# A change to a kernel

A Trainium2 kernel in raw Bass. Each change is traced through the code before it is run; then its result is given, and at the end why.

## The inputs

From the reference program:

~~~python
D_MODEL = 1024
BATCH = 1
SEQ = 256
DEPTH = 1
CHUNK = 64
Q_BLOCK = 128
DSA_HEADS = 8
DSA_HEAD_DIM = D_MODEL // DSA_HEADS
IDX_HEADS = 8
IDX_DIM = 64
IDX_TOPK_MAX = 256
GLA_HEADS = 4
GLA_DK = D_MODEL // 2 // GLA_HEADS
GLA_DV = D_MODEL // GLA_HEADS
GATE_RANK = 16
GATE_TAU = 16.0
N_EXPERTS = 32
TOP_K = 4
D_FF = D_MODEL
SWIGLU_LIMIT = 7.0
SWIGLU_ALPHA = 1.702
EXPERT_BLOCK = 128
EPS = 1e-6
IN_SIZES = (DSA_HEADS * DSA_HEAD_DIM, DSA_HEADS * DSA_HEAD_DIM, DSA_HEADS * DSA_HEAD_DIM,
            IDX_HEADS * IDX_DIM, IDX_DIM, IDX_HEADS,
            GLA_HEADS * GLA_DK, GLA_HEADS * GLA_DK, GLA_HEADS * GLA_DV, GLA_HEADS * GLA_DV,
            GATE_RANK, D_MODEL, D_MODEL)
IN_WIDTH = sum(IN_SIZES)
kernel_name = 'hybrid_dsa_gla_moe_adaln_block'
_drawn_inputs = setup_inputs
def setup_inputs(seed: int = 0) -> dict:
    key = jax.random.key(seed)
    ks = jax.random.split(key, 24)
    D = D_MODEL
    def nrm(k, shape, scale):
        return jax.random.normal(k, shape, jnp.float32) * scale
    return {
        'x': nrm(ks[0], (BATCH, SEQ, D), 1.0),
        'c': nrm(ks[1], (BATCH, D), 1.0),
        'w_ada': nrm(ks[2], (DEPTH, D, 6 * D), D ** -0.5),
        'b_ada': nrm(ks[3], (DEPTH, 6 * D), 0.02),
        'norm1_g': 1.0 + nrm(ks[4], (DEPTH, D), 0.02),
        'w_in': nrm(ks[5], (DEPTH, D, IN_WIDTH), D ** -0.5),
        'w_gate_lr': nrm(ks[6], (DEPTH, GATE_RANK, GLA_HEADS * GLA_DK), GATE_RANK ** -0.5),
        'b_gate': nrm(ks[7], (DEPTH, GLA_HEADS * GLA_DK), 0.1),
        'gla_norm_g': 1.0 + nrm(ks[8], (DEPTH, GLA_DV), 0.02),
        'w_branch_a': nrm(ks[9], (DEPTH, DSA_HEADS * DSA_HEAD_DIM, D), (DSA_HEADS * DSA_HEAD_DIM) ** -0.5),
        'w_branch_b': nrm(ks[10], (DEPTH, GLA_HEADS * GLA_DV, D), (GLA_HEADS * GLA_DV) ** -0.5),
        'w_out': nrm(ks[11], (DEPTH, D, D), D ** -0.5),
        'norm2_g': 1.0 + nrm(ks[12], (DEPTH, D), 0.02),
        'router_w': nrm(ks[13], (DEPTH, D, N_EXPERTS), D ** -0.5),
        'router_b': nrm(ks[14], (DEPTH, N_EXPERTS), 0.01),
        'w_gate_up': nrm(ks[15], (DEPTH, N_EXPERTS, D, 2 * D_FF), D ** -0.5),
        'b_gate_up': nrm(ks[16], (DEPTH, N_EXPERTS, 2 * D_FF), 0.02),
        'w_down': nrm(ks[17], (DEPTH, N_EXPERTS, D_FF, D), D_FF ** -0.5),
        'b_down': nrm(ks[18], (DEPTH, N_EXPERTS, D), 0.02),
        'final_g': 1.0 + nrm(ks[19], (D,), 0.02),
    }
def setup_inputs(seed=0):
    import zlib
    import numpy as np
    out = dict(_drawn_inputs(seed))
    spreads = {}
    factors = {'gla_norm_g': 3.889,
     'b_gate_up': 6.732,
     'b_down': 8.0,
     'final_g': 7.897,
     'router_b': 3.764}
    for name, (base, spread) in spreads.items():
        noise = np.random.default_rng([zlib.crc32(name.encode()), seed]).standard_normal(out[name].shape)
        drawn = base * np.exp(spread * noise) if base else spread * noise
        out[name] = __import__('jax').numpy.asarray(drawn.astype(out[name].dtype))
    for name, factor in factors.items():
        out[name] = (out[name] * factor).astype(out[name].dtype)
    return out
~~~

## The kernel

This version passes the check below. Parts that the changes do not touch are left out, as marked.

~~~python
from contextlib import ExitStack
import concourse.bass as bass
from concourse import mybir
F32 = mybir.dt.float32
I32 = mybir.dt.int32
BF16 = mybir.dt.bfloat16
ALU = mybir.AluOpType
ACT = mybir.ActivationFunctionType
AX = mybir.AxisListType
ds = bass.ds
P = 128
CHUNK = 64
# ... lines 13 to 15 left out
TOP_K = 4
LIMIT = 7.0
# ... lines 18 to 21 left out
SLOTS = 32
GROUPS = 4
# ... lines 24 to 57 left out
def hybrid_block(nc, x, c, w_ada, b_ada, norm1_g, w_in, w_gate_lr, b_gate, gla_norm_g, w_branch_a, w_branch_b, w_out,
                 norm2_g, router_w, router_b, w_gate_up, b_gate_up, w_down, b_down, final_g, out):
    _, T, D = x.shape
    TT, KT = T // P, D // P
    H = D // P
    IH = 8
    GH = 4
    DV = D // GH
    NCH = T // CHUNK
    RANK = w_gate_lr.shape[1]
    E = w_gate_up.shape[1]
    MAXB = E + T * TOP_K // SLOTS
    NT = MAXB + 2
    MINB = T * TOP_K // SLOTS
    NP2 = 4
    assert TT == 2 and KT == 8 and D // GH // 2 == P and w_gate_lr.shape[2] == GH * P and E == 32
    sizes = dict(qa=D, ka=D, va=D, qi=IH * IDX_DIM, ki=IDX_DIM, wi=IH, qb=GH * P, kb=GH * P, vb=D, gb=D, lr=RANK, ga=D, gm=D)
    col, at = {}, 0
    for name, n in sizes.items():
        col[name] = at
        at += n
    def columns(w, a, n):
        return w[0, :, a:a + n].rearrange("(k p) n -> p k n", p=P)
    def piece_source(kind, i):
        w = {"ada": w_ada, "wa": w_branch_a, "wb": w_branch_b, "wo": w_out}.get(kind, w_in)
        return columns(w, col.get(kind, 0) + 512 * i, 512)
    with ExitStack() as ctx:
        KB = 1024
        base = 16512
        def sb(name, at_kb, shape, dt=F32):
            return nc.alloc_sbuf_tensor_at(name, shape, dt, offset=base + int(at_kb * KB))
        def sem(name):
            return ctx.enter_context(nc.semaphore(name))
# ... lines 91 to 97 stand in the diff
        qe = sb("qe", 76, [P, GH, T])
        ke = sb("ke", 80, [P, GH, T])
        kd = sb("kd", 84, [P, GH, T])
        kdt = sb("kdt", 88, [P, TT, GH * P])
        S = [None, sb("S1", 72, [P, GH * DV]), sb("S2", 84, [P, GH * DV]), sb("S3", 92, [P, GH * DV])]
        z = sb("z", 84, [P, GH * T])
        wiT = sb("wiT", 88, [IH, T])
        softp = sb("softp", 88, [P, GH * T])
        reset = sb("reset", 92, [P, GH * T])
# ... lines 107 to 109 left out
        xs = sb("xs", 104, [P, TT, D])
        hT = sb("hT", 112, [P, KT, T])
        h2 = sb("h2", 112, [P, TT, D])
        modp = [sb(f"modp{i}", 120 + 2 * i, [P, 512]) for i in range(4)]
        qaT = sb("qaT", 120, [P, H, T])
        gaT = sb("gaT", 120, [P, KT, T])
        junk = sb("junk", 120, [P, D])
        kaT = sb("kaT", 128, [P, H, T])
        gmT = sb("gmT", 128, [P, KT, T])
        va = sb("va", 136, [P, TT, D])
        mergedT = sb("mergedT", 136, [P, KT, T])
        yb = sb("yb", 144, [P, TT, D])
        bgu = sb("bgu", 144, [3 * E, 2 * D])
        xn = sb("xn", 152, [P, TT, D])
        rel = [sb(f"rel{i}", 152 + 2 * i, [P, 512]) for i in range(2)]
        ojunk = sb("ojunk", 166, [P, DV])
        yaT = sb("yaT", 152, [P, H, T])
        ybT = sb("ybT", 160, [P, KT, T])
        h2T = sb("h2T", 160, [P, KT, T])
        wgl = sb("wgl", 160, [RANK, GH * P])
        wsm = sb("wsm", 162, [P, KT, P])
        lrT = sb("lrT", 167, [RANK, T])
        prob = [sb(f"prob{i}", 168 + 2 * i, [P, 512]) for i in range(4)]
        probT = [sb(f"probT{i}", 176 + 2 * i, [P, 512]) for i in range(4)]
# ... lines 134 to 140 stand in the diff
        keep = [sb("keep0", 188.5, [P, P]), sb("keep1", 189, [P, T])]
        modq = [sb(f"modq{i}", 184 + 2 * i, [P, 512]) for i in range(2)]
        tmp = sb("tmp", 188, [P, 512])
        fgb = sb("fgb", 190, [P, D])
        ident = sb("ident", 194, [P, P])
# ... lines 146 to 148 left out
        before = sb("before", 195.5, [P, P])
        silc = sb("silc", 196, [P, KT, 32])
        gng = sb("gng", 200.75, [P, DV])
        wr = sb("wr", 201.75, [P, KT, E])
        rb = sb("rb", 202.75, [1, E])
        m_at = [203.0]
        def small(name, shape, dt=F32):
            n = 1
            for s in shape[1:]:
                n *= s
            t = sb(name, m_at[0], shape, dt)
# ... lines 160 to 173 stand in the diff
        mx = small("mx", [P, 24])
        nmx = small("nmx", [P, 24])
        esum = small("esum", [P, 24])
# ... lines 177 to 198 left out
        steps8 = small("steps8", [P, T // SLOTS])
        over = sb("over", 188.25, [P, E, T // SLOTS])
# ... lines 201 to 205 left out
        table_used = small("table_used", [1, E], I32)
# ... lines 207 to 209 left out
        of_block = small("of_block", [3 * E, NT])
        primer = small("primer", [P, 14])
        usedf = small("usedf", [1, E])
# ... lines 213 to 233 stand in the diff
        tile_full = sem("tile_full")
# ... lines 235 to 242 stand in the diff
        gain1_ready = sem("gain1_ready")
        csig_ready, silc_ready, xss_ready, xvar_ready, xroot_ready, xn_ready = (
            sem(n) for n in ("csig_ready", "silc_ready", "xss_ready", "xvar_ready", "xroot_ready", "xn_ready"))
        softp_ready, gsum_ready, gexp_ready, gdiff_ready, gdec_ready, kd_ready = (
            sem(n) for n in ("softp_ready", "gsum_ready", "gexp_ready", "gdiff_ready", "gdec_ready", "kd_ready"))
        rel_used, at_masked, s_ready = sem("rel_used"), sem("at_masked"), sem("s_ready")
        nmx_ready, exp_ready, prob_ready, gsig_ready = sem("nmx_ready"), sem("exp_ready"), sem("prob_ready"), sem("gsig_ready")
        oss_ready, ovar_ready, oroot_ready, yb_ready = (sem(n) for n in ("oss_ready", "ovar_ready", "oroot_ready", "yb_ready"))
        merged_ready, x2_ready, x2ss_ready, x2var_ready, x2root_ready, h2_ready = (
            sem(n) for n in ("merged_ready", "x2_ready", "x2ss_ready", "x2var_ready", "x2root_ready", "h2_ready"))
        eofc_ready = sem("eofc_ready")
        rneg_ready, rexp_ready, chosen_ready, wts_ready, tables_ready = (
            sem(n) for n in ("rneg_ready", "rexp_ready", "chosen_ready", "wts_ready", "tables_ready"))
        gu_in = [sem(f"gu_in{j}") for j in range(4)]
        dn_in = [sem(f"dn_in{j}") for j in range(4)]
# ... lines 258 to 269 stand in the diff
        iota_ready, add_done, last_full = sem("iota_ready"), sem("add_done"), sem("last_full")
        fss_ready, fvar_ready, froot_ready, fin_ready, stored = (
            sem(n) for n in ("fss_ready", "fvar_ready", "froot_ready", "fin_ready", "stored"))
        def tile(name):
            return bank[NUMBER[name] % 8]
        def wait_tile(eng, name):
            eng.wait_ge(tile_full, NUMBER[name] + 1)
        def wait_out(eng, name):
            eng.wait_ge(out_act if TAKER[name] == "A" else out_dve, OUT_COUNT[name])
        class Steps:
            def __init__(self, eng, own):
                self.eng, self.own, self.count, self.last = eng, own, {}, None
            def __call__(self, ins, signal=None):
# ... lines 283 to 285 left out
                self.last = (signal, self.count[signal.name])
            def settle(self):
                self.eng.wait_ge(*self.last)
# ... lines 289 to 308 stand in the diff
            for q in range(4):
# ... lines 310 to 326 stand in the diff
            sp.wait_ge(stored, 16 * TT)
        @block.gpsimd
        def _(pool):
            step = Steps(pool, pool_step)
            step(nc.gpsimd.memset(ident[:], 0.0))
# ... lines 332 to 334 left out
            step(nc.gpsimd.iota(iota[:], [[1, SLOTS]], base=0, channel_multiplier=0, allow_small_or_imprecise_dtypes=True))
            step.settle()
            step(nc.gpsimd.affine_select(out=ident[:], in_=ident[:], compare_op=ALU.not_equal, fill=1.0, base=0,
                                         pattern=[[-1, P]], channel_multiplier=1))
            for q in range(4):
                v = stack[32 * q:32 * q + 32, :]
                step.settle()
                step(nc.gpsimd.affine_select(out=v, in_=v, compare_op=ALU.not_equal, fill=1.0, base=0,
                                             pattern=[[-1, 32]], channel_multiplier=1))
            step.settle()
# ... lines 345 to 347 left out
            step.settle()
            step(nc.gpsimd.memset(reset[:].rearrange("p (c i) -> p c i", i=CHUNK)[:, :, 0:1], 0.0), consts_ready)
            wait_out(pool, "AT")
            for half in range(2):
                v = AT[64 * half:64 * half + 64, :].rearrange("p (c i) -> p c i", i=CHUNK)
                step(nc.gpsimd.affine_select(out=v, in_=v, compare_op=ALU.is_ge, fill=0.0, base=0,
                                             pattern=[[0, 2 * GH], [1, CHUNK]], channel_multiplier=-1), at_masked)
            wait_tile(pool, "ya3")
            pool.dma_start(sc2g[:], norm2_g[0:1, :].to_broadcast([P, D])).then_inc(g2_in, 16)
            for part, dst in ((2, gt1), (3, sh2), (5, gt2), (4, fgb)):
                pool.dma_start(dst[:], b_ada[0:1, part * D:(part + 1) * D].to_broadcast([P, D])).then_inc(brow_in, 16)
# ... lines 359 to 361 left out
            pool.dma_start(bd[:], b_down[0]).then_inc(bd_in, 16)
            wait_out(pool, "ab5")
            pool.dma_start(fgb[:], final_g.rearrange("(a n) -> a n", a=1).to_broadcast([P, D])).then_inc(fg_in, 16)
            step(nc.gpsimd.iota(steps8[:], [[SLOTS, T // SLOTS]], base=0, channel_multiplier=0,
                                allow_small_or_imprecise_dtypes=True))
            step.settle()
            step(nc.gpsimd.memset(steps8[:, 0:1], -1.0))
            for i in range(3):
                step(nc.gpsimd.iota(expert_no[E * i:E * (i + 1), :], [[0, 1]], base=0, channel_multiplier=1,
                                    allow_small_or_imprecise_dtypes=True))
# ... lines 372 to 392 stand in the diff
                    ins = A(o, i, f, **kw)
                    if n == len(ops) - 1:
# ... lines 395 to 402 stand in the diff
            act.wait_ge(xvar_ready, 1)
            step(A(root[:, 0:TT], sqe[:, 0:TT], ACT.Sqrt), xroot_ready)
            for i in range(4):
                take(f"ada{i}", (modp[i][:], tile(f"ada{i}")[:], ACT.Copy, {}))
# ... lines 407 to 409 left out
            take("small", (kiT[0:64, :], tile("small")[0:64, 0:T], ACT.Copy, {}),
                 (kiT[64:P, :], tile("small")[0:64, 0:T], ACT.Copy, {}),
                 (wiT[:], tile("small")[64:64 + IH, 0:T], ACT.Copy, dict(scale=float(IH) ** -0.5)),
                 (lrT[:], tile("small")[96:96 + RANK, 0:T], ACT.Copy, {}))
            for i in range(2):
# ... lines 415 to 421 stand in the diff
            step.settle()
            step(A(softp[:], z[:], ACT.Abs))
            step.settle()
            step(A(softp[:], softp[:], ACT.Exp, scale=-1.0))
            step.settle()
            step(A(softp[:], softp[:], ACT.Ln, bias=1.0), softp_ready)
            def take_qk(dst, kind, i):
                take(f"{kind}{i}", (dst[:, 2 * i:2 * i + 2, :].rearrange("p a b -> p (a b)"), tile(f"{kind}{i}")[:], ACT.Copy, {}))
            def take_rows(dst, kind, i):
                cc, t = divmod(i, TT)
                take(f"{kind}{i}", (dst[:, t, 512 * cc:512 * cc + 512], tile(f"{kind}{i}")[:], ACT.Copy, {}))
# ... lines 433 to 449 left out
            for t in range(TT):
                take(f"kdT{t}", (kdt[:, t, :], tile(f"kdT{t}")[:], ACT.Copy, {}))
            take("AT", (AT[:], tile("AT")[:], ACT.Copy, {}))
# ... lines 453 to 473 left out
            def take_ya(i):
                t, half = divmod(i, 2)
# ... lines 476 to 505 left out
            def take_T(dst, kind, i):
                t, half = divmod(i, 2)
# ... lines 508 to 528 left out
            step(A(warm[:, 0:1], ident[:, 0:1], ACT.Sqrt))
            for i in range(4):
                cc, t = divmod(i, TT)
                act.wait_ge(x2_ready, i + 1)
                step.settle()
# ... lines 534 to 538 left out
            step(A(warm[:, 1:2], ident[:, 0:1], ACT.Exp))
            for i in range(4):
                take_T(h2T, "hh", i)
            take("rp", (rpart[:], tile("rp")[:, 0:T], ACT.Copy, {}))
# ... lines 543 to 545 left out
            take("wt", (wT[:], tile("wt")[0:E, 0:T], ACT.Copy, {}))
            def take_gathered(count):
                act.wait_ge(gath_full, count)
                A(gx[:], turn_bank[:, 0:256], ACT.Copy).then_inc(gx_out, 1)
            def take_turned(count):
                act.wait_ge(gxT_full, count)
                A(xg[:].rearrange("p r s -> p (r s)"), xgT_bank[:, 0:256], ACT.Copy).then_inc(xg_out, 1)
            def gate_curve(count):
                act.wait_ge(gcl_ready, count)
                A(sig[:], gcl[:], ACT.Sigmoid, scale=ALPHA).then_inc(sig_ready, 1)
            def take_weights(count):
                act.wait_ge(selwT_full, count)
# ... lines 558 to 564 stand in the diff
            nb = act.value_load(table_n[0:1, 0:1], min_val=MINB, max_val=MAXB)
            take_gathered(2)
            gate_curve(1)
            take_turned(2)
            take_weights(1)
            with act.Fori(1, nb) as g:
                g1_ = act.snap(g + 1)
                g2_ = act.snap(g + 2)
# ... lines 573 to 577 left out
            take_rows_out(act.snap(nb + 1))
            step(A(warm[:, 0:1], ident[:, 0:1], ACT.Sqrt))
            for t in range(TT):
                act.wait_ge(add_done, t + 1)
                step(A(junk2[:], xs[:, t, :], ACT.Square, accum_out=sq[:, t:t + 1]), fss_ready)
                step.settle()
# ... lines 584 to 586 left out
        def _(dve):
            V = nc.vector
            step = Steps(dve, dve_step)
            def chain(ins, signal=None):
                step(ins, signal)
                step.settle()
            def inverse_root(n, count, seen, var_ready, root_ready, first=0):
                c_ = slice(first, first + n)
                dve.wait_ge(*seen)
                chain(V.tensor_scalar(sqe[:, c_], sq[:, c_], 1.0 / count, EPS, ALU.mult, ALU.add), var_ready)
                dve.wait_ge(root_ready, 1 if n > 1 else first + 1)
                chain(V.reciprocal(rt_a[:, c_], root[:, c_]))
                chain(V.tensor_tensor(rt_b[:, c_], rt_a[:, c_], rt_a[:, c_], ALU.mult))
                chain(V.tensor_tensor(rt_b[:, c_], rt_b[:, c_], sqe[:, c_], ALU.mult))
# ... lines 601 to 613 stand in the diff
            chain(V.tensor_tensor(gain1[:, 0:4], tile("colA")[:, KT:KT + 4], bcol[:, KT:KT + 4], ALU.add), out_dve)
            chain(V.tensor_tensor(gain1[:, 0:4], gain1[:, 0:4], g1[:, 0:4], ALU.mult))
            def take_xT(i):
                t, half = divmod(i, 2)
                wait_tile(dve, f"xT{i}")
                for j in range(4):
                    k = 4 * half + j
                    step(V.tensor_scalar(hT[:, k, t * P:(t + 1) * P], tile(f"xT{i}")[:, j * P:(j + 1) * P],
                                         gain1[:, k:k + 1], shift1[:, k:k + 1], ALU.mult, ALU.add), out_dve if j == 3 else None)
# ... lines 623 to 625 left out
            chain(V.tensor_tensor(gain1[:, 4:8], tile("colB")[:, 0:4], bcol[:, KT + 4:2 * KT], ALU.add), out_dve)
            chain(V.tensor_tensor(gain1[:, 4:8], gain1[:, 4:8], g1[:, 4:8], ALU.mult), gain1_ready)
# ... lines 628 to 631 left out
            chain(V.tensor_tensor_scan(G[:], reset[:], z[:], 0.0, ALU.mult, ALU.add))
            Gc = G[:].rearrange("p (c i) -> p c i", i=CHUNK)
            chain(V.tensor_copy(gsum[:].rearrange("p h n -> p (h n)").unsqueeze(2), Gc[:, :, CHUNK - 1:CHUNK]), gsum_ready)
            step(V.tensor_tensor(softp[:].rearrange("p (c i) -> p c i", i=CHUNK),
                                 gsum[:].rearrange("p h n -> p (h n)").unsqueeze(2).to_broadcast([P, GH * NCH, CHUNK]), Gc,
# ... lines 637 to 724 left out
            dve.wait_ge(late_in, 48)
# ... lines 726 to 738 left out
            for i in range(4):
                t, half = divmod(i, 2)
# ... lines 741 to 836 left out
            chain(V.tensor_reduce(eofc[:], le[:], AX.X, ALU.add))
            step(V.tensor_copy(eofw[:], eofc[:].to_broadcast([NT, 3 * E])), eofc_ready)
            chain(V.tensor_tensor(cumx[:], cum[:], blocks[:], ALU.subtract))
            for t in range(TT):
                chain(V.scalar_tensor_tensor(slot_id[:, t, :], cumx[:], float(SLOTS), tile("rt")[:, t * E:(t + 1) * E],
                                             ALU.mult, ALU.add), out_dve if t == 1 else None)
                chain(V.scalar_tensor_tensor(slot_id[:, t, :], slot_id[:, t, :], 1.0, chosen[:, t, :], ALU.add, ALU.mult))
                chain(V.tensor_scalar(slot_id[:, t, :], slot_id[:, t, :], -1.0, None, ALU.add))
# ... lines 845 to 848 left out
            step(V.tensor_scalar(need_w[:], eof[:], 16.0, 16.0, ALU.mult, ALU.add))
            chain(V.tensor_scalar(usedf[:], cumx[0:1, :], 1.0, None, ALU.add))
            step(V.tensor_copy(table_w[:], need_w[:]))
            step(V.tensor_copy(table_used[:], usedf[:]))
            chain(V.tensor_copy(table_n[:], cum[0:1, E - 1:E]), tables_ready)
            def select(e):
                for t in range(TT):
                    ins = V.tensor_scalar(sel[:, t, :], iota[:], slot_id[:, t, ds(e, 1)], None, ALU.is_equal)
                ins.then_inc(sel_ready, 1)
            def select_weights(e, g):
                V.tensor_scalar(esel[:], ones[0:3 * E, 0:SLOTS], of_block[:, g], None, ALU.mult)
                for t in range(TT):
                    ins = V.tensor_scalar(selw[:, t, :, :], iota[:].unsqueeze(1).to_broadcast([P, GROUPS, SLOTS]),
                                          slot_id[:, t, ds(e, 1)], wts[:, t, ds(e, 1)], ALU.is_equal, ALU.mult)
                ins.then_inc(selw_ready, 1)
            def next_slots(count):
                V.tensor_scalar(iota[:], iota[:], float(SLOTS), None, ALU.add).then_inc(iota_ready, 1)
                dve.wait_ge(iota_ready, count)
# ... lines 867 to 877 stand in the diff
                step(V.memset(primer[:, n:n + 1], 0.0), s_)
            e0 = dve.value_load(table_e[0:1, 0:1], min_val=0, max_val=E - 1)
            e1 = dve.value_load(table_e[0:1, 1:2], min_val=0, max_val=E - 1)
            e2 = dve.value_load(table_e[0:1, 2:3], min_val=0, max_val=E - 1)
            select(e0)
            select_weights(e0, slice(0, 1))
# ... lines 884 to 889 left out
            select_weights(e1, slice(1, 2))
# ... lines 891 to 894 left out
            nb = dve.value_load(table_n[0:1, 0:1], min_val=MINB, max_val=MAXB)
            with dve.Fori(1, nb) as g:
                g1_ = dve.snap(g + 1)
                g2_ = dve.snap(g + 2)
                e_next = dve.value_load(table_e[0:1, ds(g + 1, 1)], min_val=0, max_val=E - 1)
                e_after = dve.value_load(table_e[0:1, ds(g + 2, 1)], min_val=0, max_val=E - 1)
                hidden(g2_, g1_)
                dve.wait_ge(selwT_full, g1_)
                select_weights(e_next, ds(g + 1, 1))
                dve.wait_ge(gath_full, g2_)
                dve.wait_ge(selw_ready, g2_)
# ... lines 906 to 912 stand in the diff
                chain(V.tensor_tensor(xs[:, t, :], xs[:, t, :], rowt[:].rearrange("p q n -> p (q n)"), ALU.add), add_done)
            inverse_root(TT, D, (fss_ready, TT), fvar_ready, froot_ready)
            dve.wait_ge(fg_in, 16)
            dve.wait_ge(gu_in[0], 16 * E)
# ... lines 917 to 919 left out
        def _(pe):
            M = nc.tensor.matmul
# ... lines 922 to 934 left out
            def modulation_part(name, a):
                w = arrived("ada", a)
                ps = begin(name)
                for r in range(2):
                    for q in range(4):
                        k = 4 * r + q
                        ins = M(ps[32 * q:32 * q + 32, :], silc[:, k, :], w[:, k, :], start=(r == 0), stop=(r == 1),
                                tile_position=(0, 32 * q))
                full(ins)
            def by_feature(kind, c, src):
                w = arrived(kind, c)
                for j in range(2):
                    ps = begin(f"{kind}{2 * c + j}")
                    for f in range(2):
                        for k in range(KT):
                            a = (2 * j + f) * P
                            ins = M(ps[:, f * T:(f + 1) * T], w[:, k, a:a + P], src[:, k, :], start=(k == 0), stop=(k == KT - 1))
                    full(ins)
            def by_token(kind, c, src):
                w = arrived(kind, c)
                for t in range(TT):
                    ps = begin(f"{kind}{2 * c + t}")
                    for k in range(KT):
                        ins = M(ps[:], src[:, k, t * P:(t + 1) * P], w[:, k, :], start=(k == 0), stop=(k == KT - 1))
                    full(ins)
            def transposes(name, src, t, half):
                ps = begin(name)
                for j in range(4):
                    a = (4 * half + j) * P
# ... lines 964 to 969 stand in the diff
                for f in range(4):
                    ins = M(ps[:, a + f:a + f + 1], modp[i][:, f * P:(f + 1) * P], inv32[:, 0:1], start=True, stop=True)
# ... lines 972 to 974 left out
            for i in range(4):
                t, half = divmod(i, 2)
                pe.wait_ge(xn_ready, t + 1)
                transposes(f"xT{i}", xn, t, half)
# ... lines 979 to 985 left out
            pe.wait_ge(wsm_in, 32)
            ps = begin("small")
            for k in range(KT):
# ... lines 989 to 993 left out
                ins = M(ps[:, 0:T], wsm[:, k, :], hT[:, k, :], start=(k == 0), stop=(k == KT - 1))
# ... lines 995 to 998 left out
            for t in range(TT):
                ins = M(ps[:, t * IH:(t + 1) * IH], wiT[:, t * P:(t + 1) * P], ident[0:IH, 0:IH], start=True, stop=True)
            full(ins)
            pe.wait_ge(wgl_in, 16)
# ... lines 1003 to 1079 left out
            def attend(i):
                ps = begin(f"ya{i}")
                t, half = divmod(i, 2)
# ... lines 1083 to 1088 left out
                else:
                    wait_out(pe, f"pt{3 + 2 * half}")
# ... lines 1091 to 1115 left out
            for i in range(4):
                t, half = divmod(i, 2)
# ... lines 1118 to 1139 left out
            for i in range(4):
                t, half = divmod(i, 2)
# ... lines 1142 to 1154 left out
            for i in range(4):
                t, half = divmod(i, 2)
                pe.wait_ge(h2_ready, i + 1)
# ... lines 1158 to 1160 left out
            pe.wait_ge(late_in, 48)
# ... lines 1162 to 1167 left out
            wait_out(pe, "rp")
# ... lines 1169 to 1184 left out
            for t in range(TT):
                ins = nc.tensor.transpose(ps[0:E, t * P:(t + 1) * P], wts[:, t, :], ident[:])
            full(ins)
            def gather():
                for t in range(TT):
                    for c in range(GROUPS):
                        ins = M(turn_bank[32 * c:32 * c + 32, 0:256], sel[:, t, :], h2[:, t, 256 * c:256 * c + 256],
                                start=(t == 0), stop=(t == TT - 1))
                ins.then_inc(gath_full, 1)
            def gather_transposes():
                for r in range(2):
                    ins = nc.tensor.transpose(xgT_bank[:, r * P:(r + 1) * P], gx[:].rearrange("p (i r) -> p r i", r=2)[:, r, :],
                                              ident[:])
                ins.then_inc(gxT_full, 1)
            def weight_transposes():
                for t in range(TT):
                    ins = nc.tensor.transpose(y_bank[:, t * P:(t + 1) * P], selw[:, t, :, :].rearrange("p a s -> p (a s)"), ident[:])
                ins.then_inc(selwT_full, 1)
            def hidden_transposes():
                for r in range(2):
                    ins = nc.tensor.transpose(turn_bank[:, r * P:(r + 1) * P], act_t[:].rearrange("p (i r) -> p r i", r=2)[:, r, :],
                                              ident[:])
                ins.then_inc(actT_full, 1)
            def gate_up(q, landed):
                pe.wait_ge(gu_in[q], landed)
                for r in range(2):
                    for c in range(GROUPS):
                        ins = M(hid_bank[32 * c:32 * c + 32, :], xg[:, r, 32 * q:32 * q + 32],
                                gu_slot[q][:, r, :, 256 * c:256 * c + 256], start=(q == 0 and r == 0), stop=(q == 3 and r == 1))
                ins.then_inc(gu_used[q] if q < 3 else gu_full, 1)
            def gate_up_bias():
                for c in range(GROUPS):
# ... lines 1217 to 1246 stand in the diff
            landed0 = pe.value_load(table_w[0:1, 0:1], min_val=16, max_val=16 * E)
            wait_out(pe, "te")
            pe.wait_ge(sel_ready, 1)
# ... lines 1250 to 1266 left out
            pe.wait_ge(act_ready, 1)
            hidden_transposes()
            with pe.Fori(1, nb) as g:
                g1_ = pe.snap(g + 1)
                g2_ = pe.snap(g + 2)
                landed = pe.value_load(table_w[0:1, ds(g, 1)], min_val=16, max_val=16 * E)
                landed_before = pe.value_load(table_w[0:1, ds(g - 1, 1)], min_val=16, max_val=16 * E)
                pe.wait_ge(xg_out, g1_)
                gate_up(0, landed)
                gate_up(1, landed)
# ... lines 1277 to 1280 left out
                down(landed_before)
                gate_up(2, landed)
                pe.wait_ge(selw_ready, g1_)
# ... lines 1284 to 1292 stand in the diff
            pe.wait_ge(actT_out, nb)
            pe.wait_ge(selw_out, nb)
# ... lines 1295 to 1301 stand in the diff
    import numpy as np
    import concourse.bacc as bacc
    from concourse.bass_utils import run_bass_kernel_spmd
# ... lines 1305 to 1314 left out
~~~

## The check

Each version is built for the chip and then run in the instruction-level simulator with its race detector on. The run must end, and the outputs must be finite and agree with the reference within bounds. A version can fail by a data race, a semaphore race, a deadlock, NaN or inf, wrong values, a read of memory that it has not written, or a refusal by the build. The simulator fills memory that was never written with NaN and refuses most reads of bytes that still belong to an earlier tile.

## Change 1, to the kernel above

~~~diff
--- before.py
+++ after.py
@@ -91,7 +91,7 @@
         piece = [sb(f"piece{i}", 16 * i, [P, KT, 512]) for i in range(NP2)]
         gu_slot = [sb(f"gu_slot{j}", 16 * j, [P, 2, 2, D]) for j in range(4)]
         dn_slot = [sb(f"dn_slot{j}", 64 + 8 * j, [P, 2, D]) for j in range(4)]
-        bd = sb("bd", 96, [E, D])
+        bd = sb("bd", 180, [E, D])
         bias3 = sb("bias3", 100, [3 * E, 2 * D], BF16)
         vb = sb("vb", 64, [P, TT, D])
         G = sb("G", 72, [P, GH * T])
@@ -134,7 +134,7 @@
         gt1 = sb("gt1", 168, [P, D])
         sc2g = sb("sc2g", 172, [P, D])
         sh2 = sb("sh2", 176, [P, D])
-        gt2 = sb("gt2", 180, [P, D])
+        gt2 = sb("gt2", 96, [P, D])
         score = [sb("score0", 184, [P, P]), sb("score1", 184.5, [P, T])]
         work = [[sb("work00", 185.5, [P, P]), sb("work01", 186, [P, P])],
                 [sb("work10", 186.5, [P, T]), sb("work11", 187.5, [P, T])]]
@@ -160,14 +160,13 @@
             m_at[0] += (n * 4 + 31) // 32 * 32 / KB
             assert base + m_at[0] * KB <= 229368
             return t
-        bcol = small("bcol", [P, 2 * KT])
-        ccol = small("ccol", [P, KT])
+        params = small("params", [P, 4 * KT + GH])
+        ccol, bcol = params[:, 0:KT], params[:, KT:3 * KT]
+        g1, bg = params[:, 3 * KT:4 * KT], params[:, 4 * KT:4 * KT + GH]
         csig = small("csig", [P, KT])
-        g1 = small("g1", [P, KT])
         gain1 = small("gain1", [P, KT])
         shift1 = small("shift1", [P, KT])
         wis = small("wis", [P, TT, IH])
-        bg = small("bg", [P, GH])
         gsum = small("gsum", [P, GH, NCH])
         decay = small("decay", [P, GH, NCH])
         top8 = [small(f"top8_{i}", [P, 8]) for i in range(2)]
@@ -213,21 +212,23 @@
         iota = small("iota", [P, SLOTS])
         warm = small("warm", [P, 2])
         rowt = sb("rowt", 176, [P, TT, 512])
-        gx = sb("gx", 128, [P, 256])
-        xg = sb("xg", 129, [P, 2, P])
-        gcl = sb("gcl", 130, [P, 256])
-        ucl = sb("ucl", 131, [P, 256])
-        sig = sb("sig", 132, [P, 256])
-        act_t = sb("act_t", 133, [P, 256])
-        actT = sb("actT", 134, [P, 2, P])
-        ysb = sb("ysb", 136, [P, 512])
-        sel = sb("sel", 144, [P, TT, SLOTS])
-        selw = sb("selw", 144.5, [P, TT, GROUPS, SLOTS])
-        selwT = sb("selwT", 145.5, [P, T])
-        wT = sb("wT", 147, [E, T])
-        esel = sb("esel", 148, [3 * E, SLOTS], BF16)
+        param_rows = sb("param_rows", 144, [4 * KT + GH, P])
+        gx = sb("gx", 120, [P, 256])
+        xg = sb("xg", 121, [P, 2, P])
+        sig = sb("sig", 122, [P, 256])
+        gcl = sb("gcl", 123, [P, 256])
+        act_t = sb("act_t", 124, [P, 256])
+        actT = sb("actT", 125, [P, 2, P])
+        ysb = sb("ysb", 126, [P, 256])
+        selwT = sb("selwT", 127, [P, T])
+        selw = sb("selw", 128, [P, TT, GROUPS, SLOTS])
+        sel = sb("sel", 129, [P, TT, SLOTS])
+        esel = sb("esel", 129.5, [3 * E, SLOTS], BF16)
+        wT = sb("wT", 130, [E, T])
         final = sb("final", 0, [P, TT, D])
-        junk2 = sb("junk2", 138, [P, D])
+        junk2 = sb("junk2", 136, [P, D])
+        gu_land = [sb(f"gu_land{q}", 136 + 16 * q, [P, 2, 2, D]) for q in range(2)]
+        dn_land = [sb(f"dn_land{q}", 168 + 8 * q, [P, 2, D]) for q in range(2)]
         bank = [ctx.enter_context(nc.psum_tensor(f"bank{i}", [P, 512], F32)) for i in range(8)]
         hid_bank, y_bank, turn_bank, xgT_bank = bank[4], bank[5], bank[6], bank[7]
         sum_bank = [[bank[0], bank[1]], [bank[2], bank[3]]]
@@ -235,8 +236,8 @@
         out_act = sem("out_act")
         out_dve = sem("out_dve")
         piece_in = [sem(f"piece_in{i}") for i in range(NP2)]
-        x_in, c_in, g1_in, bcol_in, wsm_in, wgl_in, misc_in, late_in = (
-            sem(n) for n in ("x_in", "c_in", "g1_in", "bcol_in", "wsm_in", "wgl_in", "misc_in", "late_in"))
+        x_in, wsm_in, wgl_in, late_in = (sem(n) for n in ("x_in", "wsm_in", "wgl_in", "late_in"))
+        param_in, param_full, param_out = (sem(n) for n in ("param_in", "param_full", "param_out"))
         g2_in, fg_in, brow_in = sem("g2_in"), sem("fg_in"), sem("brow_in")
         pool_step, dve_step, act_step = sem("pool_step"), sem("dve_step"), sem("act_step")
         consts_ready = sem("consts_ready")
@@ -258,12 +259,14 @@
         bgu_in, bd_in = sem("bgu_in"), sem("bd_in")
         gu_used = [sem(f"gu_used{j}") for j in range(3)]
         dn_used = [sem(f"dn_used{j}") for j in range(3)]
-        bias3_ready = sem("bias3_ready")
+        gu_near = [sem(f"gu_near{q}") for q in range(2)]
+        dn_near = [sem(f"dn_near{q}") for q in range(2)]
+        bias3_ready, bias_done = sem("bias3_ready"), sem("bias_done")
         sel_ready, gath_full, gx_out, gxT_full, xg_out = (
             sem(n) for n in ("sel_ready", "gath_full", "gx_out", "gxT_full", "xg_out"))
         selw_ready, selwT_full, selw_out = sem("selw_ready"), sem("selwT_full"), sem("selw_out")
-        gu_full, gcl_ready, ucl_ready, sig_ready, gs_ready, act_ready = (
-            sem(n) for n in ("gu_full", "gcl_ready", "ucl_ready", "sig_ready", "gs_ready", "act_ready"))
+        gu_full, gcl_ready, sig_ready, gs_ready, act_ready = (
+            sem(n) for n in ("gu_full", "gcl_ready", "sig_ready", "gs_ready", "act_ready"))
         actT_full, actT_out, y_full, y_out = (
             sem(n) for n in ("actT_full", "actT_out", "y_full", "y_out"))
         numbers_ready = sem("numbers_ready")
@@ -289,20 +292,35 @@
         block = ctx.enter_context(nc.Block())
         @block.sync
         def _(sp):
+            def gate_up_rows(e, q):
+                rows = slice(2 * P * q, 2 * P * (q + 1))
+                return (w_gate_up[0, e, rows, :].rearrange("(p r) n -> p (r n)", r=2) if isinstance(e, int) else
+                        w_gate_up[0, ds(e, 1), rows, :].rearrange("a (p r) n -> p (a r n)", r=2))
+            def down_rows(e, q):
+                rows = slice(2 * P * q, 2 * P * (q + 1))
+                return (w_down[0, e, rows, :].rearrange("(p r) n -> p (r n)", r=2) if isinstance(e, int) else
+                        w_down[0, ds(e, 1), rows, :].rearrange("a (p r) n -> p (a r n)", r=2))
             def load_gate_up(e, q):
-                rows = slice(2 * P * q, 2 * P * (q + 1))
-                sp.dma_start(gu_slot[q][:].rearrange("p r u n -> p (r u n)"),
-                             w_gate_up[0, e, rows, :].rearrange("(p r) n -> p (r n)", r=2) if isinstance(e, int) else
-                             w_gate_up[0, ds(e, 1), rows, :].rearrange("a (p r) n -> p (a r n)", r=2)).then_inc(gu_in[q], 16)
+                sp.dma_start(gu_slot[q][:].rearrange("p r u n -> p (r u n)"), gate_up_rows(e, q)).then_inc(gu_in[q], 16)
             def load_down(e, q):
-                rows = slice(2 * P * q, 2 * P * (q + 1))
-                sp.dma_start(dn_slot[q][:].rearrange("p r n -> p (r n)"),
-                             w_down[0, e, rows, :].rearrange("(p r) n -> p (r n)", r=2) if isinstance(e, int) else
-                             w_down[0, ds(e, 1), rows, :].rearrange("a (p r) n -> p (a r n)", r=2)).then_inc(dn_in[q], 16)
+                sp.dma_start(dn_slot[q][:].rearrange("p r n -> p (r n)"), down_rows(e, q)).then_inc(dn_in[q], 16)
+            def land_gate_up(e, q):
+                sp.dma_start(gu_land[q][:].rearrange("p r u n -> p (r u n)"), gate_up_rows(e, q)).then_inc(gu_near[q], 16)
+            def land_down(e, q):
+                sp.dma_start(dn_land[q][:].rearrange("p r n -> p (r n)"), down_rows(e, q)).then_inc(dn_near[q], 16)
             for n, (kind, i, last) in enumerate(PIECES):
                 if n >= NP2:
                     wait_tile(sp, PIECES[n - NP2][2])
                 sp.dma_start(piece[n % NP2][:], piece_source(kind, i)).then_inc(piece_in[n % NP2], 16)
+                if n == 3:
+                    sp.dma_start(wsm[:, :, 0:96], columns(w_in, col["ki"], 96)).then_inc(wsm_in, 16)
+                    sp.dma_start(wsm[:, :, 96:P], columns(w_in, col["lr"], 32)).then_inc(wsm_in, 16)
+                if n == 4:
+                    sp.dma_start(wgl[:], w_gate_lr[0]).then_inc(wgl_in, 16)
+                if n == 7:
+                    sp.dma_start(gng[:], gla_norm_g[0:1, :].to_broadcast([P, DV])).then_inc(late_in, 16)
+                    sp.dma_start(wr[:], router_w[0].rearrange("(k p) n -> p k n", p=P)).then_inc(late_in, 16)
+                    sp.dma_start(rb[:], router_b[0:1, :]).then_inc(late_in, 16)
                 if kind in ("wa", "wb"):
                     wait_tile(sp, "o3")
                     load_down(0, 2 * (kind == "wb") + i)
@@ -310,17 +328,35 @@
                 user = [last for n, (_, _, last) in enumerate(PIECES) if n % NP2 == q][-1]
                 wait_tile(sp, user)
                 load_gate_up(0, q)
+            sp.wait_ge(bias3_ready, 1)
+            land_gate_up(1, 0)
+            wait_tile(sp, "rp")
+            land_gate_up(1, 1)
+            sp.wait_ge(h2_ready, 4)
+            land_down(1, 0)
+            sp.wait_ge(bias_done, 1)
+            land_down(1, 1)
             sp.wait_ge(tables_ready, 1)
-            with sp.Fori(1, E) as e:
-                free = sp.value_load(table_used[0:1, ds(e, 1)], min_val=1, max_val=MAXB + 1)
-                for q in range(4):
+            def second_half(e):
+                free = sp.value_load(table_used[0:1, e:e + 1] if isinstance(e, int) else table_used[0:1, ds(e, 1)],
+                                     min_val=1, max_val=MAXB + 1)
+                for q in (2, 3):
                     sp.wait_ge(gu_in[q], 16 * e)
                     sp.wait_ge(gu_used[q] if q < 3 else gu_full, free)
                     load_gate_up(e, q)
-                for q in range(4):
+                for q in (2, 3):
                     sp.wait_ge(dn_in[q], 16 * e)
                     sp.wait_ge(dn_used[q] if q < 3 else y_full, free)
                     load_down(e, q)
+            with sp.Fori(1, E - 1) as e:
+                second_half(e)
+                for q in range(2):
+                    sp.wait_ge(gu_in[q], 16 * e + 16)
+                    land_gate_up(sp.snap(e + 1), q)
+                for q in range(2):
+                    sp.wait_ge(dn_in[q], 16 * e + 16)
+                    land_down(sp.snap(e + 1), q)
+            second_half(E - 1)
             for t in range(TT):
                 sp.wait_ge(fin_ready, t + 1)
                 sp.dma_start(out[0, t * P:(t + 1) * P, :], final[:, t, :]).then_inc(stored, 16)
@@ -372,21 +408,29 @@
                 step.settle()
             step(nc.gpsimd.iota(number[:], [[0, 1]], base=0, channel_multiplier=1,
                                 allow_small_or_imprecise_dtypes=True), numbers_ready)
+            pool.wait_ge(tables_ready, 1)
+            with pool.Fori(1, E) as e:
+                free = pool.value_load(table_used[0:1, ds(e, 1)], min_val=1, max_val=MAXB + 1)
+                for q in range(2):
+                    pool.wait_ge(gu_near[q], 16 * e)
+                    pool.wait_ge(gu_used[q], free)
+                    for r in range(2):
+                        for u in range(2):
+                            nc.gpsimd.tensor_copy(gu_slot[q][:, r, u, :], gu_land[q][:, r, u, :]).then_inc(gu_in[q], 4)
+                for q in range(2):
+                    pool.wait_ge(dn_near[q], 16 * e)
+                    pool.wait_ge(dn_used[q], free)
+                    for r in range(2):
+                        nc.gpsimd.tensor_copy(dn_slot[q][:, r, :], dn_land[q][:, r, :]).then_inc(dn_in[q], 8)
         @block.scalar
         def _(act):
             step = Steps(act, act_step)
             A = nc.scalar.activation
-            act.dma_start(ccol[:], c[0].rearrange("(k p) -> p k", p=P), allow_slow_non_contiguous=True).then_inc(c_in, 16)
+            act.dma_start(param_rows[0:KT, :], c[0].rearrange("(k p) -> k p", p=P)).then_inc(param_in, 16)
+            act.dma_start(param_rows[KT:3 * KT, :], b_ada[0, 0:2 * D].rearrange("(k p) -> k p", p=P)).then_inc(param_in, 16)
+            act.dma_start(param_rows[3 * KT:4 * KT, :], norm1_g[0].rearrange("(k p) -> k p", p=P)).then_inc(param_in, 16)
+            act.dma_start(param_rows[4 * KT:4 * KT + GH, :], b_gate[0].rearrange("(h p) -> h p", p=P)).then_inc(param_in, 16)
             act.dma_start(xs[:], x[0].rearrange("(t p) n -> p t n", p=P)).then_inc(x_in, 16)
-            act.dma_start(bcol[:], b_ada[0, 0:2 * D].rearrange("(k p) -> p k", p=P), allow_slow_non_contiguous=True).then_inc(bcol_in, 16)
-            act.dma_start(g1[:], norm1_g[0].rearrange("(k p) -> p k", p=P), allow_slow_non_contiguous=True).then_inc(g1_in, 16)
-            act.dma_start(wsm[:, :, 0:96], columns(w_in, col["ki"], 96)).then_inc(wsm_in, 16)
-            act.dma_start(wsm[:, :, 96:P], columns(w_in, col["lr"], 32)).then_inc(wsm_in, 16)
-            act.dma_start(wgl[:], w_gate_lr[0]).then_inc(wgl_in, 16)
-            act.dma_start(bg[:], b_gate[0].rearrange("(h p) -> p h", p=P), allow_slow_non_contiguous=True).then_inc(misc_in, 16)
-            act.dma_start(gng[:], gla_norm_g[0:1, :].to_broadcast([P, DV])).then_inc(late_in, 16)
-            act.dma_start(wr[:], router_w[0].rearrange("(k p) n -> p k n", p=P)).then_inc(late_in, 16)
-            act.dma_start(rb[:], router_b[0:1, :]).then_inc(late_in, 16)
             def take(name, *ops):
                 wait_tile(act, name)
                 for n, (o, i, f, kw) in enumerate(ops):
@@ -395,8 +439,10 @@
                         step(ins, out_act)
                     else:
                         step(ins)
-            act.wait_ge(c_in, 16)
-            step(A(csig[:], ccol[:], ACT.Sigmoid), csig_ready)
+            act.wait_ge(param_full, 1)
+            step(A(params[:], bank[7][:, 0:4 * KT + GH], ACT.Copy), param_out)
+            step.settle()
+            step(A(csig[:], ccol, ACT.Sigmoid), csig_ready)
             act.wait_ge(x_in, 16)
             for t in range(TT):
                 step(A(xn[:, t, :], xs[:, t, :], ACT.Square, accum_out=sq[:, t:t + 1]), xss_ready)
@@ -415,7 +461,6 @@
                 take(f"qi{i}", (qiT[:, 2 * i:2 * i + 2, :].rearrange("p a b -> p (a b)"), tile(f"qi{i}")[:], ACT.Copy,
                                 dict(scale=IDX_DIM ** -0.5)))
             take("wi", (wis[:].rearrange("p t h -> p (t h)"), tile("wi")[:, 0:TT * IH], ACT.Copy, {}))
-            act.wait_ge(misc_in, 16)
             for i in range(2):
                 take(f"z{i}", *[(z[:, (2 * i + j) * T:(2 * i + j + 1) * T], tile(f"z{i}")[:, j * T:(j + 1) * T], ACT.Identity,
                                  dict(bias=bg[:, 2 * i + j:2 * i + j + 1])) for j in range(2)])
@@ -558,7 +603,7 @@
                 A(selwT[:], y_bank[:, 0:T], ACT.Copy).then_inc(selw_out, 1)
             def take_rows_out(count):
                 act.wait_ge(y_full, count)
-                A(ysb[:], y_bank[:], ACT.Copy).then_inc(y_out, 1)
+                A(ysb[:], y_bank[:, 0:256], ACT.Copy).then_inc(y_out, 1)
             take_gathered(1)
             take_turned(1)
             act.wait_ge(tables_ready, 1)
@@ -601,13 +646,11 @@
                 chain(V.tensor_scalar(rt_b[:, c_], rt_b[:, c_], -0.5, 1.5, ALU.mult, ALU.add))
                 chain(V.tensor_tensor(rs[:, c_], rt_a[:, c_], rt_b[:, c_], ALU.mult))
             dve.wait_ge(csig_ready, 1)
-            chain(V.tensor_tensor(csig[:], csig[:], ccol[:], ALU.mult))
+            chain(V.tensor_tensor(csig[:], csig[:], ccol, ALU.mult))
             step(V.tensor_copy(silc[:], csig[:].unsqueeze(2).to_broadcast([P, KT, 32])), silc_ready)
             inverse_root(TT, D, (xss_ready, TT), xvar_ready, xroot_ready)
             for t in range(TT):
                 step(V.tensor_scalar(xn[:, t, :], xs[:, t, :], rs[:, t:t + 1], None, ALU.mult), xn_ready)
-            dve.wait_ge(g1_in, 16)
-            dve.wait_ge(bcol_in, 16)
             chain(V.tensor_scalar(bcol[:, KT:2 * KT], bcol[:, KT:2 * KT], 1.0, None, ALU.add))
             wait_tile(dve, "colA")
             step(V.tensor_tensor(shift1[:], tile("colA")[:, 0:KT], bcol[:, 0:KT], ALU.add))
@@ -867,11 +910,11 @@
             def hidden(full_count, count):
                 dve.wait_ge(gu_full, full_count)
                 V.tensor_scalar(gcl[:], hid_bank[:, 0:256], LIMIT, None, ALU.min).then_inc(gcl_ready, 1)
-                V.tensor_scalar(ucl[:], hid_bank[:, 256:512], LIMIT, -LIMIT, ALU.min, ALU.max).then_inc(ucl_ready, 1)
+                V.tensor_scalar(hid_bank[:, 256:512], hid_bank[:, 256:512], LIMIT, -LIMIT, ALU.min, ALU.max)
                 dve.wait_ge(sig_ready, count)
-                V.tensor_tensor(gcl[:], gcl[:], sig[:], ALU.mult).then_inc(gs_ready, 1)
+                V.scalar_tensor_tensor(gcl[:], hid_bank[:, 0:256], LIMIT, sig[:], ALU.min, ALU.mult).then_inc(gs_ready, 1)
                 dve.wait_ge(gs_ready, count)
-                V.scalar_tensor_tensor(act_t[:], ucl[:], 1.0, gcl[:], ALU.add, ALU.mult).then_inc(act_ready, 1)
+                V.scalar_tensor_tensor(act_t[:], hid_bank[:, 256:512], 1.0, gcl[:], ALU.add, ALU.mult).then_inc(act_ready, 1)
                 dve.wait_ge(actT_full, count)
                 V.tensor_copy(actT[:].rearrange("p r s -> p (r s)"), turn_bank[:, 0:256]).then_inc(actT_out, 1)
             for n, s_ in enumerate(gu_used + [gu_full] + dn_used + [y_full]):
@@ -906,7 +949,7 @@
                 next_slots(g2_)
                 select(e_after)
             for t in range(TT):
-                dve.wait_ge(last_full, t + 1)
+                dve.wait_ge(last_full, 2)
                 for q in range(2):
                     ins = V.tensor_tensor(rowt[:, q, :], sum_bank[t][q][:], gt2[:, 512 * q:512 * q + 512], ALU.mult)
                 chain(ins)
@@ -964,6 +1007,8 @@
                     ins = nc.tensor.transpose(ps[:, j * P:(j + 1) * P], src[:, t, a:a + P], ident[:])
                 full(ins)
             pe.wait_ge(consts_ready, 1)
+            pe.wait_ge(param_in, 64)
+            nc.tensor.transpose(bank[7][:, 0:4 * KT + GH], param_rows[:], ident[0:4 * KT + GH, 0:4 * KT + GH]).then_inc(param_full, 1)
             pe.wait_ge(silc_ready, 1)
             def modulation_columns(ps, a, i):
                 wait_out(pe, f"ada{i}")
@@ -1217,30 +1262,25 @@
                     M(hid_bank[32 * c:32 * c + 32, :], esel[:],
                       bias3[:].rearrange("p (u n) -> p u n", u=2)[:, :, 256 * c:256 * c + 256], start=False, stop=False)
             def down(landed):
-                for pair in range(2):
-                    for h in range(2):
-                        pe.wait_ge(dn_in[2 * pair + h], landed)
+                for q in range(4):
+                    pe.wait_ge(dn_in[q], landed)
                     for r in range(2):
-                        for half in range(2):
-                            for h in range(2):
-                                c = 2 * pair + h
-                                a = 32 * (2 * half + h)
-                                ins = M(y_bank[a:a + 32, :], actT[:, r, 32 * c:32 * c + 32],
-                                        dn_slot[c][:, r, 512 * half:512 * half + 512],
-                                        start=(pair == 0 and r == 0), stop=(pair == 1 and r == 1))
-                                if r == 1 and half == 1:
-                                    ins.then_inc(dn_used[c] if c < 3 else y_full, 1)
-            def scatter(last=False):
-                for t in range(TT):
-                    for q in range(2):
-                        ins = M(sum_bank[t][q][:], selwT[64 * q:64 * q + 64, t * P:(t + 1) * P], ysb[64 * q:64 * q + 64, :],
-                                start=False, stop=last)
-                    if last:
-                        ins.then_inc(last_full, 1)
+                        for c in range(GROUPS):
+                            ins = M(y_bank[32 * c:32 * c + 32, 0:256], actT[:, r, 32 * q:32 * q + 32],
+                                    dn_slot[q][:, r, 256 * c:256 * c + 256], start=(q == 0 and r == 0), stop=(q == 3 and r == 1))
+                    ins.then_inc(dn_used[q] if q < 3 else y_full, 1)
+            def scatter(turn, last=False):
+                for c in range(GROUPS):
+                    t = (c + turn) % 2
+                    ins = M(sum_bank[t][c // 2][:, 256 * (c % 2):256 * (c % 2) + 256], selwT[32 * c:32 * c + 32, t * P:(t + 1) * P],
+                            ysb[32 * c:32 * c + 32, :], start=False, stop=last)
+                if last:
+                    ins.then_inc(last_full, 1)
             def bias_rows():
                 for t in range(TT):
                     for q in range(2):
-                        M(sum_bank[t][q][:], wT[:, t * P:(t + 1) * P], bd[:, 512 * q:512 * q + 512], start=True, stop=False)
+                        ins = M(sum_bank[t][q][:], wT[:, t * P:(t + 1) * P], bd[:, 512 * q:512 * q + 512], start=True, stop=False)
+                ins.then_inc(bias_done, 1)
             pe.wait_ge(bias3_ready, 1)
             pe.wait_ge(tables_ready, 1)
             nb = pe.value_load(table_n[0:1, 0:1], min_val=MINB, max_val=MAXB)
@@ -1284,9 +1324,10 @@
                 gate_up_bias()
                 gate_up(3, landed)
                 pe.wait_ge(y_out, g)
-                scatter()
+                scatter(0)
                 pe.wait_ge(gx_out, g2_)
                 gather_transposes()
+                scatter(1)
                 weight_transposes()
                 pe.wait_ge(act_ready, g1_)
                 hidden_transposes()
@@ -1295,7 +1336,9 @@
             landed_last = pe.value_load(table_w[0:1, ds(nb - 1, 1)], min_val=16, max_val=16 * E)
             down(landed_last)
             pe.wait_ge(y_out, nb)
-            scatter(last=True)
+            scatter(0, last=True)
+            nc.tensor.transpose(xgT_bank[:, 0:P], ident[:], ident[:])
+            scatter(1, last=True)
 _INS = ['x', 'c', 'w_ada', 'b_ada', 'norm1_g', 'w_in', 'w_gate_lr', 'b_gate', 'gla_norm_g', 'w_branch_a', 'w_branch_b',
         'w_out', 'norm2_g', 'router_w', 'router_b', 'w_gate_up', 'b_gate_up', 'w_down', 'b_down', 'final_g']
 def kernel(**inputs):
~~~

### Trace

1. The hunks in order.
- `bd` 96→180 KB, `gt2` 180→96.
- `params` [P,36] replaces `bcol`, `ccol`, `g1`, `bg`.
- `param_rows` appears at 144. The expert-loop buffers are repacked into 120..131, `ucl` goes, `ysb` becomes [P,256], and `gu_land` 136..168 and `dn_land` 168..184 appear.
- Four input semaphores go; `param_*`, `gu_near`, `dn_near` and `bias_done` come.
- SP takes over the `wsm`, `wgl`, `gng`, `wr`, `rb` loads, lands quarters 0 and 1 in the new buffers, and loads quarters 2 and 3 directly.
- Pool copies landed quarters into the slots, with increments of 4 and 8.
- ACT loads parameter rows and copies `bank[7]` to `params`.
- `hidden` clamps in `hid_bank` in place. DVE waits `last_full` 2.
- PE transposes the parameters, `down` writes 256 columns, and `scatter` has two turns of K=32 matmuls, with a transpose between them.

2. Parameters. Rows 0..7, 8..23, 24..31 and 32..35 fill all 36 partitions. Four DMAs share `param_in`, and PE waits for the full 64, so no partial count can pass. `ident` is covered by `consts_ready`. The output is `bank[7][:, 0:36]`. ACT waits `param_full`, copies, and settles on `param_out` before reading `ccol`. DVE reads `ccol`, `bcol` and `g1` only after `csig_ready`, which follows that settle. Could tile 7 overwrite bank 7 early? PE waits `silc_ready` before any modulation matmul, and that follows `csig_ready`. Closed. The four old tensors had 64+32+32+32 = 160 bytes; now 144 rounds to 160, so the addresses from `gsum` on stay.

3. Moved loads on SP. At n=3 nothing has been waited on yet. At n=4 SP waits only for the last tile of piece 0, which needs neither `wsm` nor `wgl`. The counts remain 32, 16 and 48. `wgl` is 160..162 and `wsm` 162..166, clear of `xn` (152..160). No cycle is printed.

4. Swap of `bd` and `gt2`. The old `gt2` load at 180 came after `wait_tile(pool, "ya3")`, which frees `probT[2]` and `probT[3]`; `bd` is loaded later on Pool, so 180 is free for it. At 96, `S3` ends at 92+4 = 96 and `bias3` starts at 100. Owners in lines 107 to 109 are left out; the printed lines show no conflict.

5. Repacked loop buffers. 120..127 holds `gx`, `xg`, `sig`, `gcl`, `act_t`, `actT`, `ysb`, one KB each; `selwT` is 127..128, `selw` 128..129, `sel` 129..129.25, `esel` from 129.5 for 64 bytes, `wT` 130..131. None overlap. The previous owners there (`gaT`, `gmT`, `junk`) belong to the merge and norm phase, before routing.

6. First landings. `land_gate_up(1, 0)` covers 136..152. SP has waited for the last tile of every piece, so the product reading `mergedT` is done, and `bias3_ready` follows the use of `bgu`; its producer is left out. `land_gate_up(1, 1)` covers 152..168 and waits `rp`, the tile read from `h2T`. `land_down(1, 0)` covers `gt1` and `sc2g`, after `h2_ready` 4. `land_down(1, 1)` covers `sh2` and `bd`, after `bias_done`, incremented by the last matmul reading `bd`; matmuls complete in order per the Trainium skill's TensorE page.

7. Landing loop counts. At e=1 Pool waits `gu_near[0]` 16 and `gu_used[0]` free, then four copies give 4·4 = 16, so `gu_in[0]` goes 16→32. SP waits 16+16 = 32, then lands expert 2. At e=15 the count reaches 256 and SP lands 16. SP's loop ends at e=30, landing 31; `second_half(31)` loads its other half, and Pool's last trip copies 31, giving 512. `dn_in` gets 8·2 = 16. The copies cover r in 0..1 and u in 0..1, the whole slot. PE reads only at full multiples of 16.

8. Could Pool overwrite a slot before expert 0's DMA landed, since it does not wait `gu_in`? With expert 0 having a block, `free` counts the primer plus its blocks, and PE increments `gu_used` only after waiting `gu_in`. With 1024 assignments over 32 experts drawn as given, an empty expert 0 is unlikely. Later Pool writes wait for `gu_near` or `dn_near`, whose landing SP issues only after its wait on `gu_in` or `dn_in` for the earlier copies.

9. Deadlock? PE needs quarters 0 and 1 of e before `down` of the preceding block. Pool copies them first, needing only `gu_used` from gate_up of the preceding block, and their landing was issued in SP's previous trip. Then `down` runs and frees `dn_used` and `y_full`. SP waiting `y_full` in `second_half` blocks none of these. No cycle.

10. `hidden`. Each instruction has one PSUM tensor input, and the in-place output is fp32, legal by the Trainium skill's PSUM page. Is the clamp complete before the fourth instruction reads it? Between them stands the multiply, and `gs_ready` is awaited; VectorE is strict FIFO, so the clamp is behind that completion. The overwrite of `gcl` waits `sig_ready`, after ACT's read. PE's next write to `hid_bank` follows `act_ready`. The algebra min(gate)·sig·(clamped up+1) is kept.

11. `down`. Quadrant c holds output columns 256c..256c+255; each quadrant starts at q=0, r=0 and ends at q=3, r=1. ACT copies exactly 256 columns.

12. `scatter`. Turn 0: c0→bank0 low, c1→bank2 high, c2→bank1 low, c3→bank3 high. Turn 1: c0→bank2 low, c1→bank0 high, c2→bank3 low, c3→bank1 high. All eight halves are covered once. Different row tiles meet a bank only across turns. The Trainium skill's PSUM page says such writes must not coincide. Between turns stands `gather_transposes()` with K=128, or at the end the `ident` transpose, occupying every row group. Row start 96 is among the allowed tile positions in the TensorE page. `bias_rows` opened all four banks; both last turns stop their halves, and DVE waits 2.

13. WAR on scatter(1): `weight_transposes` follows it, so ACT's new `selwT` comes later; the next `down` also follows, protecting `ysb`. The final dummy transpose writes `xgT_bank`. ACT's last `take_turned` precedes its last `take_rows_out`, and PE waits `y_out` nb. ACT is strict FIFO. Closed.

14. Tail. `rowt` 176..180 lies on `dn_land[1]`, and `junk2` on `gu_land[0]`. With expert 31 used, PE waits `dn_in` and `gu_in` 512 before the last down, which leads to `last_full`, so Pool's reads are over. `final` is additionally behind `gu_in[0]` 16·E.

15. No certain fault appears. Residual risks are empty experts 0 or 31, engine increments of 4 and 8, and a hidden owner of 96..100 KB. The riskiest new access is scatter's second turn into a bank another row tile wrote, closed by the interposed K=128 transposes. A pass is forecast.

Verdict before the run: it passes the check (chance of passing: 77 in 100).

### Result

The version failed with a data race.

~~~text
PsumBankConflict: PSUM bank conflict (core 0): PE WRITE(bank2) and the earlier PE WRITE(bank2) both use PSUM bank 2, partitions 0-31, and nothing orders them: the earlier instruction is PE instruction #1097 and engine PE is only synchronized with PE instructions through #1075. PSUM collision: two Tensor Engine matmuls from different row tiles (stationary operands at SBUF partitions 32 and 0, tiling mode 32x128) write the same PSUM bank quadrant (partitions 0-127 and 0-127) without ordering. The PE array runs different row tiles of one tiling mode concurrently; on trn2 this is NRT error 1004 (PSUM_COLLISION) at 4 or more fp32 columns per matmul and silently wrong sums at 1-2 columns.
Prior Instruction I-2985 :  PE Matmult out=[dt.float32@bank2_set+256:[[512, 128], [1, 256]]] in=[dt.float32@ysb_196_set+8192:[[256, 32], [1, 256]], dt.float32@selwT_197_set+8320:[[256, 32], [1, 128]]] start_tensor_calc=False stop_tensor_calc=False tile_size=(32, 128) tile_position=(32, 0) 
Current Instruction I-2991 :  PE Matmult out=[dt.float32@bank2_set:[[512, 128], [1, 256]]] in=[dt.float32@ysb_196_set:[[256, 32], [1, 256]], dt.float32@selwT_197_set+128:[[256, 32], [1, 128]]] start_tensor_calc=False stop_tensor_calc=False tile_size=(32, 128) tile_position=(0, 0) 
~~~

## Trying a fix

The message names two PE matmuls of `scatter`. The earlier, I-2985, is `c` = 1 of `scatter(0)`: it starts at row 32 and writes the upper half of bank 2. The current one, I-2991, is `c` = 0 of `scatter(1)`: row 0, lower half of bank 2. PE is synchronized only through #1075, and the later write is #1097. The new line `scatter(1)` set this off. Step 12 took the K=128 transposes between the turns as a barrier, but they wait for nothing that `scatter(0)` signals. The tail has the same slip around its `ident` transpose. A repair can make PE wait for a completion of turn 0 before turn 1. A dedicated count serves the loop; `last_full`, already incremented by turn 0, serves the tail. From one block to the next, `y_full` and `y_out` already give that order.

~~~diff
--- before.py
+++ after.py
@@ -263,4 +263,5 @@
         dn_near = [sem(f"dn_near{q}") for q in range(2)]
         bias3_ready, bias_done = sem("bias3_ready"), sem("bias_done")
+        turn_done = sem("turn_done")
         sel_ready, gath_full, gx_out, gxT_full, xg_out = (
             sem(n) for n in ("sel_ready", "gath_full", "gx_out", "gxT_full", "xg_out"))
@@ -1277,4 +1278,6 @@
                 if last:
                     ins.then_inc(last_full, 1)
+                elif turn == 0:
+                    ins.then_inc(turn_done, 1)
             def bias_rows():
                 for t in range(TT):
@@ -1328,4 +1331,5 @@
                 pe.wait_ge(gx_out, g2_)
                 gather_transposes()
+                pe.wait_ge(turn_done, g)
                 scatter(1)
                 weight_transposes()
@@ -1338,5 +1342,5 @@
             pe.wait_ge(y_out, nb)
             scatter(0, last=True)
-            nc.tensor.transpose(xgT_bank[:, 0:P], ident[:], ident[:])
+            pe.wait_ge(last_full, 1)
             scatter(1, last=True)
 _INS = ['x', 'c', 'w_ada', 'b_ada', 'norm1_g', 'w_in', 'w_gate_lr', 'b_gate', 'gla_norm_g', 'w_branch_a', 'w_branch_b',
~~~

Turn 0 increments `turn_done` once per loop trip, so its count is `g` at the wait, and its last matmul completes after the other three. In the tail the first increment of `last_full` does the same, and DVE still waits for 2. The waits follow their own increments in PE order, so they cannot deadlock. One semaphore is added. The main risk is a second fault later in the loop or tail, such as an empty expert or reused landing memory. Chance of passing: 82 in 100.

The patched version stopped with an error in the simulator.

~~~text
RuntimeError: I-3062: start=False matmul into bank2 outside an open accumulation group in that PSUM bank (none started, already stopped, or the data belongs to another group): missing start=True?
~~~

### A second try, on top of the first

The run shows no bank conflict any more; the first fault is gone, and one that it hid now shows. I-3062 is a `start=False` matmul into `bank2` with no open accumulation group there. `bias_rows` opens the group of each sum bank with `start=True`, and the loop turns keep it open with `stop=False`. In the tail, `scatter(0, last=True)` passes `stop=last`, so `c` = 1 stops bank 2 through its upper half. The first matmul of `scatter(1, last=True)`, `c` = 0, then writes the lower half of bank 2. The stop therefore closes the bank, not only the columns written. The changed `stop=last`, now reached in two turns, set it off. A repair can stop each bank only at its last matmul. Turn 1 writes banks 2, 0, 3 and 1 once each, so `stop` belongs there alone.

~~~diff
--- before.py
+++ after.py
@@ -1275,5 +1275,5 @@
                     t = (c + turn) % 2
                     ins = M(sum_bank[t][c // 2][:, 256 * (c % 2):256 * (c % 2) + 256], selwT[32 * c:32 * c + 32, t * P:(t + 1) * P],
-                            ysb[32 * c:32 * c + 32, :], start=False, stop=last)
+                            ysb[32 * c:32 * c + 32, :], start=False, stop=(last and turn == 1))
                 if last:
                     ins.then_inc(last_full, 1)
~~~

Each sum bank now stays open through turn 0 of the tail and is stopped once, by its single matmul of turn 1, before DVE passes `last_full` 2 and reads it. Addresses, sums and counts are unchanged, and `last_full` is still incremented in both turns. The remaining risk lies after this point: the reads of the sum banks, `junk2` and `rowt` on the landing buffers, and the numeric comparison. The loop itself appears to have run. Chance of passing: 87 in 100.

The patched version passed the check.

The run confirms that both messages are gone; no chip ran this version. The waits cure the first fault: turn 1 is now issued only after turn 0 has completed. Correction: try 1 says "the later write is #1097", but the message gives that number to the earlier instruction. The tail's wait replaced the `ident` transpose and was never tried alone.

## Why change 1 failed

The deciding rule is in the PSUM page and the first message: different row tiles may not write one bank quadrant at once, and software must synchronize them. Before the change, `sum_bank[t][q]` was written in `scatter` only from rows `64 * q:64 * q + 64`, so each bank kept one row tile there.

The second fault has its own rule: in the simulator a `stop=True` on half of a bank's columns, on all 128 partitions as here, ends the group of the whole bank. The old `scatter` wrote each whole bank with one matmul, so its stop was also the last write. By the PSUM page, `last_mm` has no observable effect on hardware, so this fault is one of the simulator's group rule.

By the PSUM page, row tiles of one tiling mode that write one bank quadrant at the same time harm a chip. No chip ran this exact sequence, with the full-array transposes in between, so harm from it is not shown.

The trace in hindsight. Step 12 went wrong twice. It found the very pair, "Different row tiles meet a bank only across turns", then closed it with "K=128", "occupying every row group". Position in the queue is not a completion wait, and in-order completion does not say that a later write starts after an earlier one ends. Searching for a semaphore incremented by turn 0 and awaited by PE before `scatter(1)` would have found none, in the loop or in the tail.

It also accepted "both last turns stop their halves" without asking whether a stop acts on the columns written or on the bank. Listing each bank's last writer would have shown that all four are written again in turn 1, after turn 0 has stopped them.

Step 15 ranked this access riskiest but relied on the same closure. Steps 8 and 15 raised an empty expert 0 only as a possibility; the patched version leaves those lines unchanged and passes.

To carry over. When a change splits matmuls into row tiles of one tiling mode that return to a PSUM bank quadrant another row tile wrote, look for a wait or an explicit drain, before the later matmul, that implies the earlier one has completed. The increment may come from the earlier matmul or from a later PE matmul, directly or through another engine, as with `y_full` and `y_out`. Disjoint columns or a full-array transpose in between did not count as ordering for the checker. Then check, for the simulator, that no `start=False` matmul into a bank follows the stop of its group.
